# A change to a kernel

A Trainium2 kernel in raw Bass. Each change is traced through the code before it is run; then its result is given, and at the end why.

## The inputs

From the reference program:

~~~python
D_MODEL = 1024
BATCH = 1
SEQ = 512
DEPTH = 1
N_META = 16
BLOCK = 128
WINDOW = 128
HEAD_DIM = 64
A_HEADS = D_MODEL // 256
A_V_DIM = 2 * HEAD_DIM
A_WIDTH = A_HEADS * A_V_DIM
B_HEADS = D_MODEL // 128
B_KV_HEADS = max(1, B_HEADS // 4)
B_GROUP = B_HEADS // B_KV_HEADS
B_WIDTH = B_HEADS * HEAD_DIM
D_FF = -(-8 * D_MODEL // (3 * 256)) * 256
EPS = 1e-6
QA_W = A_HEADS * 2 * HEAD_DIM
KA_W = A_HEADS * 2 * HEAD_DIM
VA_W = A_WIDTH
QB_W = B_WIDTH
KB_W = B_KV_HEADS * HEAD_DIM
VB_W = B_KV_HEADS * HEAD_DIM
GATE_W = D_MODEL
PROJ_W = QA_W + KA_W + VA_W + QB_W + KB_W + VB_W + 2 * GATE_W
DEPTH_2 = 2
N_A_LAYERS = (DEPTH_2 + 1) // 2
N_C_LAYERS = DEPTH_2 // 2
D_FF_2 = 4 * D_MODEL
NEG = -1e30
CONV_WIDTH = D_MODEL // 2
CONV_GROUPS = 8
CONV_K = 3
MLA_HEADS = 8
MLA_NOPE = 64
MLA_ROPE = 32
MLA_V = 64
MLA_KV_RANK = 256
MLA_Q_RANK = 3 * MLA_KV_RANK
ROPE_THETA = 10000.0
MLA_Q_BLOCK = 128
A_IN = 3 * CONV_WIDTH + MLA_Q_RANK + MLA_KV_RANK + MLA_ROPE
NSA_HEADS = 16
def setup_inputs(seed=0):
    out = dict(first_inputs(seed))
    for name, value in second_inputs(seed + 1).items():
        if name != "x":
            out[name + "_2"] = value
    return out
def setup_inputs(seed=0):
    import zlib
    import numpy as np
    out = dict(_drawn_inputs(seed))
    spreads = {}
    factors = {'subln_gain': 3.862,
     'sink_logits': 8.0,
     'a_q_norm_2': 8.0,
     'a_kv_norm_2': 4.289,
     'c_cmp_pe_k_2': 8.0}
    for name, (base, spread) in spreads.items():
        noise = np.random.default_rng([zlib.crc32(name.encode()), seed]).standard_normal(out[name].shape)
        drawn = base * np.exp(spread * noise) if base else spread * noise
        out[name] = __import__('jax').numpy.asarray(drawn.astype(out[name].dtype))
    for name, factor in factors.items():
        out[name] = (out[name] * factor).astype(out[name].dtype)
    return out
~~~

## The kernel

This version passes the check below. Parts that the changes do not touch are left out, as marked.

~~~python
from contextlib import ExitStack
import numpy as np
import concourse.bass as bass
from concourse import mybir
from concourse.alu_op_type import AluOpType as ALU
ACT = mybir.ActivationFunctionType
AX = mybir.AxisListType
F32 = mybir.dt.float32
F16 = mybir.dt.float16
BF16 = mybir.dt.bfloat16
P = 128
T = 512
NQ = T // P
M = 16
TM = T + M
D = 1024
KD = D // P
HD = 64
# ... lines 19 to 21 left out
KFF2 = FF2 // P
# ... lines 23 to 29 left out
MLA_SCALE = 96.0 ** -0.5
TPU = 8
# ... lines 32 to 34 left out
LOOK = 4
# ... lines 36 to 39 left out
        self.name, self.kind, self.n, self.k, self.width, self.o0, self.tau0 = name, kind, n, k, width, o0, tau0
# ... lines 41 to 44 left out
class Plan:
    def __init__(self):
# ... lines 47 to 49 left out
        for name, kind, n, k, width in STAGES:
# ... lines 51 to 63 left out
            else:
                for t in range(n):
                    for kk in range(k):
# ... lines 67 to 75 left out
                        if ends:
                            self.unit_ms[tau // TPU] = self.ms
                self.tau += k * width
                self.o += n
        self.n_units = -(-self.tau // TPU)
        self.r = {}
        at = 0
# ... lines 83 to 86 left out
        at = 0
# ... lines 88 to 91 left out
        at = 0
        for name, n in SQUARES:
            self.q[name] = at
            at += n
    def step(self, tau, width, last):
        ends = (tau + width) % TPU == 0
# ... lines 98 to 102 left out
            self.out_tau.append(tau)
            self.o += 1
        if ends:
            self.unit_ms[tau // TPU] = self.ms
        self.tau += width
STAGES = (
    [("qa", "T", 4, KD, 1), ("ka", "T", 4, KD, 1), ("va", "N", NQ, KD, 4), ("qb", "T", 4, KD, 1),
     ("kb", "T", 1, KD, 1), ("vb", "N", NQ, KD, 1)]
# ... lines 111 to 118 stand in the diff
       ("ck2", "T", 1, 1, 1), ("cv2", "T", 1, 1, 1), ("gt", "N", NQ, KD, 1),
# ... lines 120 to 130 stand in the diff
CAUSAL_NAT = (((3, 0, 0, 4 * P),), ((2, 0, 0, 3 * P), (0, 3 * P, 0, P)), ((1, 0, 0, 2 * P),))
CAUSAL_KEYS = (((0, 0, 0, 4 * P),), ((1, 0, P, 3 * P), (3, 3 * P, 3 * P, P)), ((2, 0, 2 * P, 2 * P),))
FULL = tuple(((n, 0, 0, T),) for n in range(NQ))
BAND = (((0, 0, 0, 2 * P), (3, 2 * P, 2 * P, 2 * P)), ((1, 0, 0, 3 * P),), ((2, 0, P, 3 * P),))
class Kind:
    def __init__(self, name, tiles, branches, pre, nat, keys, extra, rhs):
        self.name, self.tiles, self.branches, self.pre = name, tiles, branches, pre
        self.nat, self.keys, self.extra, self.rhs = nat, keys, extra, rhs
KINDS = {k.name: k for k in (Kind("diff", 4, 1, 1, FULL, FULL, True, "ya"), Kind("win", 4, 1, 1, BAND, BAND, True, "yb"),
                             Kind("mla", 4, 1, 0, CAUSAL_NAT, CAUSAL_KEYS, False, "ymla"),
# ... lines 141 to 143 left out
        self.kind, self.j, self.half, self.b = kind, j, half, b
# ... lines 145 to 171 left out
        self.c1, self.u1, self.lse1, self.y1 = c, u, lse, y
# ... lines 173 to 212 left out
def head_rows(half):
    return slice(half * HD, (half + 1) * HD)
# ... lines 215 to 219 left out
def const_columns():
# ... lines 221 to 225 left out
        at = sum(x.shape[1] for x in parts)
# ... lines 227 to 229 left out
    swap = np.zeros((P, P))
# ... lines 231 to 240 left out
    half = 16
# ... lines 242 to 251 left out
        for half in range(2):
# ... lines 253 to 259 left out
    for _ in range(3):
# ... lines 261 to 268 left out
        for half in range(2):
# ... lines 270 to 295 left out
    at = 0
# ... lines 297 to 301 left out
CONSTANTS, KEEP_TO = const_columns()
# ... lines 303 to 314 left out
def build_program(nc, x_in, stream, consts, params, aux, out):
    ctx = ExitStack()
    with ctx:
        def sb(name, shape, dt=F32):
            return ctx.enter_context(nc.sbuf_tensor(name, shape, dt))
        def sem(name):
            return ctx.enter_context(nc.semaphore(name))
# ... lines 322 to 325 left out
        xx = sb("xx", [P, KD, 2, TM], F16)
# ... lines 327 to 334 left out
        rsq = sb("rsq", [P, T])
        rnk = sb("rnk", [P, NQ])
        tmp = sb("tmp", [P, 4, T])
        src = sb("src", [P, 2, T])
        ident = sb("ident", [P, P])
        swap = sb("swap", [P, P])
# ... lines 341 to 366 left out
        ARENA = 20800
        arena = sb("arena", [P, ARENA])
        ar16 = arena[:, :].bitcast(F16)
        def view(at, shape, dt=F32):
            n = int(np.prod(shape))
            cols = n if dt == F32 else (n + 1) // 2
            assert at + cols <= ARENA, (at, shape)
            v = arena[:, at:at + n] if dt == F32 else ar16[:, 2 * at:2 * at + n]
            if len(shape) == 2:
                v = v.rearrange("p (a b) -> p a b", a=shape[0])
            if len(shape) == 3:
                v = v.rearrange("p (a b c) -> p a b c", a=shape[0], b=shape[1])
            return v, at + cols
# ... lines 380 to 383 left out
        k1d, at = view(0, [8, T], F16)
        k2d, at = view(at, [8, T], F16)
        qd0 = at
        q1d, at = view(at, [8, T], F16)
        q2d, at = view(at, [8, T], F16)
        vd, at = view(at, [2, NQ, T])
        vmd, at = view(at, [4, P])
        km1d, at = view(at, [8, KMW], F16)
        km2d, at = view(at, [8, KMW], F16)
        qw0 = at
        q1w, at = view(at, [8, T], F16)
        q2w, at = view(at, [8, T], F16)
        k1w, at = view(at, [2, T], F16)
        k2w, at = view(at, [2, T], F16)
        km1w, at = view(at, [2, KMW], F16)
        km2w, at = view(at, [2, KMW], F16)
        vw, at = view(at, [NQ, 3 * HD])
        vmw, at = view(at, [P])
        ya4, _ = view(qd0, [4, 2, T], F16)
        yb4, _ = view(qw0, [4, 2, T], F16)
        ya_, yb_ = ([a[:, :, x, :] for x in range(2)] for a in (ya4, yb4))
        mg, at = pair(0, [KD, T])
        ffh, at = pair(0, [KFF2, T])
        stage_c, _ = view(ARENA - KEEP_TO, [KEEP_TO])
# ... lines 408 to 414 stand in the diff
        vpad, _ = view(at, [2 + T])
        qrp4, at = view(at, [2, 2, T], F16)
        krp4, at = view(at, [2, T], F16)
        qrp = [qrp4[:, x, :, :] for x in range(2)]
        krp = [krp4[:, x, :] for x in range(2)]
        qm, at = view(at, [2, 8, T], F16)
        km, at = view(at, [2, 8, T], F16)
        MLA_END = at
        vz, at = view(0, [NQ, 2, 6 * HD])
        q1h, at = view(at, [2 * N_YC, T], F16)
        q2h, at = view(at, [2 * N_YC, T], F16)
        k1h, at = view(at, [2, 4, T], F16)
        k2h, at = view(at, [2, 4, T], F16)
        kc1, at = view(at, [4, KCW], F16)
        kc2, at = view(at, [4, KCW], F16)
        cbias, at = view(at, [NQ, T])
        z, cbt1 = pair(at, [4, T])
        cbias_t, _ = view(at, [4, T])
# ... lines 433 to 435 left out
        hid16 = sq[:, 1, 0:3 * HD].bitcast(F16)
        pe_s = [hid16[:, n * HD:(n + 1) * HD] for n in range(2)]
        hid = [hid16[:, (1 + n) * P:(2 + n) * P].rearrange("p (a b) -> p a b", a=2) for n in range(2)]
        m_att, _ = view(6080, [8, T])
        def values(t, kb):
            if t.kind.name == "diff":
                return vd[:, t.half, kb, t.j * P:(t.j + 1) * P]
            a = t.half * HD
            if t.kind.name == "win":
                return vw[:, kb, a:a + P]
            if t.kind.name == "mla":
                return vzm[:, kb, t.j, a:a + P]
            at = t.j // 4 * 3 * HD + a
# ... lines 449 to 480 left out
        def lse_pieces(t, n):
            a, _ = lse_rows_of(t)
# ... lines 483 to 486 left out
        pT = ctx.enter_context(nc.psum_tensor("pT", [P, 2, 512], F32))
        pO = ctx.enter_context(nc.psum_tensor("pO", [P, 2, 512], F32))
# ... lines 489 to 498 left out
        evicted = sem("evicted")
# ... lines 500 to 504 left out
        norm_mm = sem("norm_mm")
# ... lines 506 to 527 left out
        rope_mm = sem("rope_mm")
        rope_done = sem("rope_done")
# ... lines 530 to 542 left out
        key_exped = sem("key_exped")
        unit_av = sem("unit_av")
        lse_ln = sem("lse_ln")
        lse_first = sem("lse_first")
        lse_split = sem("lse_split")
        lse_turned = sem("lse_turned")
        lse_rows = sem("lse_rows")
        S = PL.st
# ... lines 551 to 556 stand in the diff
            return pO[:, y % 2, :]
        def m_view(m, n):
            return m_att[:, n, :] if m == "mc" else xx32[:, n, 0:T]
        block = ctx.enter_context(nc.Block())
        @block.gpsimd
        def _(pool):
            pool.wait_ge(basics_ready, 1)
            def norm_power(name, meta=False):
                pool.wait_ge(mean_ready, NORM[name] + 1)
                if meta:
                    pool.tensor_tensor(rt[0:M, 1, NQ:NQ + 1], rt[0:M, 0, NQ:NQ + 1], half_neg[0:M, 0:1], ALU.pow)
                pool.tensor_tensor(rt[:, 1, 0:NQ], rt[:, 0, 0:NQ], half_neg[:, 0:NQ], ALU.pow).then_inc(rstd_ready, 1)
            norm_power("x0", meta=True)
# ... lines 570 to 586 left out
            assert filled[0] == ZERO_WIN
            norm_power("x1")
            norm_power("x2")
            norm_power("xb")
            pool.wait_ge(mm_done, PL.out_ms[S["ffd"].o0 + KD - 1])
            pool.wait_ge(rstd_ready, NORM["xb"] + 1)
            for half, a in ((0, 96), (1, 0)):
                fill(qm[a:a + 32, :, half::2, :], 0.0)
# ... lines 595 to 602 stand in the diff
            norm_power("p2")
            norm_power("mc")
            norm_power("p3")
            norm_power("md")
        @block.tensor
        def _(pe):
            unit = [-1]
            def weights(tau, n=1):
                u = tau // TPU
# ... lines 612 to 614 left out
                a = (tau % TPU) * P
                return w_hi[:, u % WR, a:a + n * P], w_lo[:, u % WR, a:a + n * P]
            def bank_free(o):
                if o >= 4:
                    pe.wait_ge(evicted, o - 3)
            def out_T(s, j, rhs, n_cols=T, meta=None, rhs_wait=None):
                o = s.o0 + j
                bank_free(o)
                ps = pS[:, o % 4, 0:n_cols]
                for k in range(s.k):
                    if rhs_wait is not None:
                        pe.wait_ge(rhs_ready, rhs_wait + k + 1)
                    tau = s.tile(j, k)
                    wh, wl = weights(tau)
                    ah, al = rhs(0, k), rhs(1, k)
                    f, l = k == 0, k == s.k - 1
                    if meta is not None:
                        mps, mr = meta
                        pe.matmul(mps, wh, mr(0, k), start=f, stop=False)
                        pe.matmul(mps, wh, mr(1, k), start=False, stop=False)
                        pe.matmul(mps, wl, mr(0, k), start=False, stop=l)
                    pe.matmul(ps, wh, ah, start=f, stop=False)
                    pe.matmul(ps, wh, al, start=False, stop=False)
                    mm = pe.matmul(ps, wl, ah, start=False, stop=l)
                    if (tau, 0) in PL.marks:
                        mm.then_inc(mm_done, 1)
            def out_N(s, lhs, meta=None):
                w = s.width * P
                for t in range(NQ):
                    bank_free(s.o0 + t)
                    ps = pS[:, (s.o0 + t) % 4, 0:w]
                    a = slice(t * P, (t + 1) * P)
                    for k in range(s.k):
                        tau = s.tile(0, k)
                        wh, wl = weights(tau, s.width)
                        f, l = k == 0, k == s.k - 1
                        if meta is not None and t == 0:
                            pe.matmul(meta, lhs(0, k)[:, T:TM], wh, start=f, stop=False)
                            pe.matmul(meta, lhs(0, k)[:, T:TM], wl, start=False, stop=False)
                            pe.matmul(meta, lhs(1, k)[:, T:TM], wh, start=False, stop=l)
                        pe.matmul(ps, lhs(0, k)[:, a], wh, start=f, stop=False)
                        pe.matmul(ps, lhs(0, k)[:, a], wl, start=False, stop=False)
                        mm = pe.matmul(ps, lhs(1, k)[:, a], wh, start=False, stop=l)
                        if (tau, t) in PL.marks:
                            mm.then_inc(mm_done, 1)
# ... lines 660 to 678 left out
            def norm_sum(name, meta=False):
                pe.wait_ge(sq_summed, PL.q[name] + dict(SQUARES)[name])
                if meta:
                    pe.matmul(pO[0:M, 1, 4:5], acc[:, T:TM], ones[:, 0:1], start=True, stop=True)
                for t in range(NQ):
                    mm = pe.matmul(pO[:, 1, t:t + 1], acc[:, t * P:(t + 1) * P], ones[:, 0:1], start=True, stop=True)
                mm.then_inc(norm_mm, 1)
            def norm_spread(name, meta=False):
                pe.wait_ge(diag_ready, NORM[name] + 1)
                if meta:
                    pe.matmul(pO[:, 1, 8:8 + M], ones[0:M, :], diag[0:M, T:TM], start=True, stop=True)
                pe.matmul(pT[:, 1, :], ones[:, :], diag[:, 0:T], start=True, stop=True).then_inc(norm_wide, 1)
            def norm(name, meta=False):
                norm_sum(name, meta)
                norm_spread(name, meta)
# ... lines 694 to 779 left out
            def sum_squares(j):
                pe.wait_ge(y_squared, j + 1)
                pe.matmul(pT[:, 1, :], ones[:, :], sq[:, 0, 0:T], start=True, stop=True).then_inc(y_summed, 1)
            def attention(run):
# ... lines 784 to 801 left out
                unit_values(run.u1 - 2)
                unit_values(run.u1 - 1)
            def of(a):
                return lambda q, k: a[q][:, k, 0:T]
            xr = of(xa)
# ... lines 807 to 809 left out
            lead(S["qa"], "x0")
            pe.wait_ge(rs_ready, 1)
            for j in range(4):
                out_T(S["ka"], j, xr, meta=(pT[:, 0, j * M:(j + 1) * M], xm))
            out_N(S["va"], full, meta=pT[0:M, 1, :])
            for j in range(4):
                out_T(S["qb"], j, xr)
            out_T(S["kb"], 0, xr, meta=(pO[:, 1, 0:M], xm))
            out_N(S["vb"], full, meta=pO[0:M, 0, 0:P])
            pe.wait_ge(tables_ready, 1)
            pe.wait_ge(evicted, S["vb"].o0 + NQ)
# ... lines 821 to 824 left out
            for n in range(KD):
                out_T(S[f"mrg_ga{n}"], 0, xr)
                out_T(S[f"mrg_gb{n}"], 0, xr)
                if n == 0:
                    pe.wait_ge(rhs_ready, PL.r["mrg"])
                out_T(S[f"mrg_a{n}"], 0, of(ya_))
                out_T(S[f"mrg_b{n}"], 0, of(yb_))
            for j in range(KD):
                out_T(S["wo"], j, of(mg), rhs_wait=None if j else PL.r["mrg"])
            lead(S["ffgu"], "x1")
            for j in range(LEAD, 2 * KFF1):
                out_T(S["ffgu"], j, xr)
            for j in range(KD):
                out_T(S["ffd"], j, of(ffh), rhs_wait=None if j else PL.r["ff"])
            norm("x2")
# ... lines 840 to 874 stand in the diff
                out_T(S["awo"], j, of(mx))
            norm("ma")
            def mlp(lay, p_in, h, m):
                lead(S[f"up{lay}"], p_in)
                for j in range(LEAD, KFF2):
                    out_T(S[f"up{lay}"], j, xr)
                for j in range(KD):
                    out_T(S[f"dn{lay}"], j, of(ffh), rhs_wait=None if j else PL.r[h])
                norm(m)
            mlp(0, "p1", "h0", "mb")
            lead(S["kvc"], "p2")
            for j in range(2):
                out_T(S["ks"], j, xr)
            pe.wait_ge(rhs_ready, PL.r["ks"])
            for c, name in enumerate(("ck1", "cv1")):
                s = S[name]
                bank_free(s.o0)
                ps = pS[:, s.o0 % 4, 0:2 * NCMP].rearrange("p (a n) -> p a n", a=2)
                bs = pO[:, c, 0:1]
# ... lines 894 to 907 left out
            for j in range(8):
                out_T(S["q2"], j, xr)
            for j in range(2):
                out_T(S["kw"], j, xr)
            out_N(S["vv"], full)
            out_T(S["ck2"], 0, lambda q, k: hid[q][:, 0, 0:2 * NCMP], n_cols=2 * NCMP, rhs_wait=PL.r["hid"])
# ... lines 914 to 925 left out
            pe.wait_ge(evicted, S["gt"].o0 + NQ)
# ... lines 927 to 935 left out
        def _(act):
# ... lines 937 to 946 left out
            def out_of(s, j=0):
                split_hi(PL.out_tau[s.o0 + j], most=splits(s, j))
            def hi(r, dst, a, scale=1.0):
                act.activation(dst, a, ACT.Identity, scale=scale).then_inc(rhs_hi, 1)
            def hi_parts(name, dst):
                for n, (a, j) in enumerate(dst):
                    out_of(S[name], n)
                    act.wait_ge(evicted, S[name].o0 + n + 1)
# ... lines 955 to 959 left out
            def norm_copy(name, after_mm=True, meta=False, to=None):
                act.wait_ge(norm_wide, NORM[name] + 1)
                f = 1.0 / WS if after_mm else 1.0
                to = rs if to is None else to
                if meta:
                    act.activation(to[:, T:TM], pO[:, 1, 8:8 + M], ACT.Copy, scale=f)
                act.activation(to[:, 0:T], pT[:, 1, :], ACT.Copy, scale=f).then_inc(rs_ready, 1)
            def head_parts(name, j, dst):
                out_of(S[name], j)
                act.wait_ge(evicted, S[name].o0 + j + 1)
                for half in range(2):
                    rows = head_rows(half)
                    ins = act.activation(dst(half)[rows], src[rows, j % 2, :], ACT.Identity)
                ins.then_inc(rhs_hi, 1)
# ... lines 974 to 984 left out
            def key_exp(t, i):
# ... lines 986 to 989 left out
                else:
                    act.wait_ge(key_scored, u + 1)
                    a = pS[:, u % 3, :]
                    if i < len(t.keys):
                        _, c0, _, n = t.keys[i][-1]
# ... lines 995 to 1024 left out
            def y_power(t):
# ... lines 1026 to 1028 left out
                act.activation(sq[:, 1, 0:T], pT[:, 1, :], ACT.Ln, scale=1.0 / P, bias=eps_col[:, :]).then_inc(y_log, 1)
# ... lines 1030 to 1090 left out
            attention(RUNS["mix"], {"diff": ya_, "win": yb_}, S["mrg_ga0"].tau0)
            for n in range(KD):
                for c, name in enumerate(("ga", "gb")):
                    s = S[f"mrg_{name}{n}"]
                    out_of(s)
                    act.wait_ge(evicted, s.o0 + 1)
# ... lines 1097 to 1100 left out
                hi(PL.r["mrg"] + n, mg[0][:, n, :], src[:, n % 2, :], 0.5 / WS)
            for n in range(KD):
                out_of(S["wo"], n)
                act.wait_ge(evicted, S["wo"].o0 + n + 1)
                square(PL.q["x1"] + n, X[:, n, 0:T])
                hi(PL.r["x1"] + n, xa[0][:, n, 0:T], X[:, n, 0:T], pcol("g_ffn", n))
            norm_copy("x1")
            for n in range(KFF1):
                out_of(S["ffgu"], 2 * n)
                act.wait_ge(evicted, S["ffgu"].o0 + 2 * n + 1)
# ... lines 1111 to 1113 left out
                hi(PL.r["ff"] + n, ffh[0][:, n, :], src[:, n % 2, :])
            for n in range(KD):
                out_of(S["ffd"], n)
                act.wait_ge(evicted, S["ffd"].o0 + n + 1)
                square(PL.q["x2"] + n, X[:, n, 0:T])
            norm_copy("x2", after_mm=False)
            for n in range(KD):
                act.wait_ge(computed, PL.s["xb"] + n + 1)
                hi(PL.r["xb"] + n, xa[0][:, n, 0:T], X[:, n, 0:T], pcol("g_pre0", n))
                square(PL.q["xb"] + n, X[:, n, 0:T])
            norm_copy("xb")
            for n in range(4):
                for j in range(3):
# ... lines 1127 to 1156 stand in the diff
                for n in range(KD):
                    out_of(s, n)
                    act.wait_ge(evicted, s.o0 + n + 1)
                    square(PL.q[m] + n, m_view(m, n))
                norm_copy(m, after_mm=False)
                if p_name is None:
                    return
                for n in range(KD):
                    act.wait_ge(computed, PL.s[p_name] + n + 1)
                    hi(PL.r[p_name] + n, xa[0][:, n, 0:T], X[:, n, 0:T], pcol(g_in, n))
                    square(PL.q[p_name] + n, X[:, n, 0:T])
            def mlp(lay, p_in, h):
                norm_copy(p_in)
                for n in range(KFF2):
                    out_of(S[f"up{lay}"], n)
                    act.wait_ge(computed, PL.s[h] + n + 1)
                    hi(PL.r[h] + n, ffh[0][:, n, :], src[:, n % 2, :])
            post_norm(S["awo"], "ma", "g_mpre0", "p1")
            mlp(0, "p1", "h0")
            post_norm(S["dn0"], "mb", "g_pre1", "p2")
            norm_copy("p2")
            for j in range(4):
                out_of(S["kvc"], j)
                act.wait_ge(evicted, S["kvc"].o0 + j + 1)
                hi(PL.r["z"] + j, z[0][:, j, :], src[:, j % 2, :])
            hi(PL.r["pe"], pe_s[0], pcol("pe", 0, 64))
            for j in range(2):
                head_parts("ks", j, lambda half: k1h[:, 0, group_of(4 * j, half), :])
            for c, name in enumerate(("ck1", "cv1")):
# ... lines 1186 to 1190 left out
                hi(PL.r["hid"] + c, hid[0][:, c, 0:2 * NCMP], src[:, c, 0:2 * NCMP], 0.5)
            for j in range(8):
                head_parts("q2", j, lambda half: q1h[:, 2 * j + half, :])
            for j in range(2):
                head_parts("kw", j, lambda half: k1h[:, 1, group_of(4 * j, half), :])
# ... lines 1196 to 1211 left out
        def _(dve):
# ... lines 1213 to 1215 left out
            def formed(s, j):
                split_lo(PL.out_tau[s.o0 + j], look=0)
                dve.wait_ge(mm_done, PL.out_ms[s.o0 + j])
            def link(ins):
                chain[0] += 1
                return ins.then_inc(dve_chain, 1)
# ... lines 1222 to 1231 left out
            def out_of(s, j=0):
                o = s.o0 + j
                split_lo(PL.out_tau[o], most=splits(s, j))
                dve.wait_ge(mm_done, PL.out_ms[o])
                return pS[:, o % 4, :]
            def lo(r, dst, a, h, scale=1.0):
                last_lo[0] = r + 1
                dve.wait_ge(rhs_hi, r + 1)
                dve.scalar_tensor_tensor(out=dst, in0=a, scalar=scale, in1=h, op0=ALU.mult,
                                         op1=ALU.subtract).then_inc(rhs_ready, 1)
            def add_square(name, k, n=T):
                q = PL.q[name] + k
                dve.wait_ge(squared, q + 1)
                if k == 0:
                    dve.tensor_copy(acc[:, 0:n], sq[:, q % 2, 0:n]).then_inc(sq_summed, 1)
                else:
                    dve.wait_ge(sq_summed, q)
                    dve.tensor_tensor(acc[:, 0:n], acc[:, 0:n], sq[:, q % 2, 0:n], ALU.add).then_inc(sq_summed, 1)
            def norm_rstd(name, n=D, meta=False, to=None):
                dve.wait_ge(norm_mm, NORM[name] + 1)
                if meta:
                    link(dve.tensor_scalar(rt[0:M, 0, NQ:NQ + 1], pO[0:M, 1, 4:5], 1.0 / n, EPS, ALU.mult, ALU.add))
                dve.tensor_scalar(rt[:, 0, 0:NQ], pO[:, 1, 0:NQ], 1.0 / n, EPS, ALU.mult, ALU.add).then_inc(mean_ready, 1)
                dve.wait_ge(rstd_ready, NORM[name] + 1)
                for t in range(NQ):
                    ins = dve.tensor_scalar(diag[:, t * P:(t + 1) * P], ident[:, :], rt[:, 1, t:t + 1], None, ALU.mult)
                if meta:
                    ins = dve.tensor_scalar(diag[0:M, T:TM], ident[0:M, 0:M], rt[0:M, 1, NQ:NQ + 1], None, ALU.mult)
                ins.then_inc(diag_ready, 1)
                if meta:
                    link(dve.tensor_scalar(rn[0:M, NQ:NQ + 1], rt[0:M, 1, NQ:NQ + 1], 1.0 / WS, None, ALU.mult))
                if to is not None:
                    link(dve.tensor_scalar(to[:, 0:NQ], rt[:, 1, 0:NQ], 1.0 / WS, None, ALU.mult))
            def norm_done(name):
                dve.wait_ge(rs_ready, NORM[name] + 1)
                sync()
            def norm(name, **kw):
                norm_rstd(name, **kw)
                norm_done(name)
            def evict(s, j, dst, r=rs):
                ps = out_of(s, j)
                dve.tensor_tensor(dst, ps, r[:, 0:T], ALU.mult).then_inc(evicted, 1)
            def evict_scaled(s, j, dst, f, r=rs):
                ps = out_of(s, j)
                dve.scalar_tensor_tensor(out=dst, in0=ps, scalar=f, in1=r[:, 0:T], op0=ALU.mult,
                                         op1=ALU.mult).then_inc(evicted, 1)
            def evict_N(s, t, dst, w, rcol):
                ps = out_of(s, t)
                dve.tensor_scalar(dst, ps[:, 0:w], rcol, None, ALU.mult).then_inc(evicted, 1)
            def parts_of(name, dst, f=1.0, rcol=None, r=rs):
                s, r0 = S[name], PL.r[name]
                for n in range(len(dst) + 1):
                    if n < len(dst):
# ... lines 1285 to 1289 left out
                        to = src[:, n % 2, 0:w]
# ... lines 1291 to 1297 left out
                        ins.then_inc(evicted, 1)
# ... lines 1299 to 1303 left out
            def moved(s, j):
                dve.wait_ge(evicted, s.o0 + j + 1)
# ... lines 1306 to 1317 left out
            def head_parts(name, n, hi_, lo_, again=None, f=1.0, r=rs):
                s, r0 = S[name], PL.r[name]
                for j in range(n + 1):
                    if j < n:
                        ps = out_of(s, j)
                        if last_lo[0]:
                            dve.wait_ge(rhs_ready, last_lo[0])
                        dve.scalar_tensor_tensor(out=src[:, j % 2, :], in0=ps, scalar=f, in1=r[:, 0:T], op0=ALU.mult,
                                                 op1=ALU.mult).then_inc(evicted, 1)
                    if j:
                        moved(s, j - 1)
                        head_lo(r0 + j - 1, lambda half: hi_(j - 1, half), lambda half: lo_(j - 1, half),
                                again and (lambda half: again(j - 1, half)), j - 1)
# ... lines 1331 to 1409 left out
            def cmp_bias(t):
# ... lines 1411 to 1414 left out
                dve.tensor_tensor(src[:, t.j % 2, :], pS[:, u % 3, :], cbias_t[:, t.j // 2, :], ALU.add).then_inc(cmp_biased, 1)
# ... lines 1416 to 1444 left out
            def lse_to_rows(t):
                dve.wait_ge(lse_turned, t.lse + 1)
                a, q = lse_rows_of(t)
                dve.tensor_copy(q, pT[:, 1, :].bitcast(F16)[a:a + 32, 0:T]).then_inc(lse_rows, 1)
# ... lines 1449 to 1526 left out
            dve.tensor_copy(swap[:, :], table("swap"))
# ... lines 1528 to 1533 left out
            dve.tensor_scalar(nsink[:, :], pcol("sink", 0, 8), -1.0, None, ALU.mult).then_inc(tables_ready, 1)
# ... lines 1535 to 1573 left out
            for t in range(NQ):
                ps = out_of(S["vb"], t).rearrange("p (a d) -> p a d", d=HD)[:, 0:2, :]
                dve.tensor_scalar(vw[:, t, :].rearrange("p (a d) -> p a d", d=HD)[:, 0::2, :], ps, rn[:, t:t + 1], None,
                                  ALU.mult).then_inc(evicted, 1)
            sync()
            attention(RUNS["mix"], {"diff": ya_, "win": yb_}, S["mrg_ga0"].tau0)
            for n in range(KD):
                for c, name in enumerate(("ga", "gb")):
                    evict(S[f"mrg_{name}{n}"], 0, tmp[:, c, :])
                for c, name in enumerate(("a", "b")):
# ... lines 1584 to 1586 left out
                    dve.scalar_tensor_tensor(out=tmp[:, 2 + c, :], in0=tmp[:, c, :], scalar=1.0, in1=ps, op0=ALU.add,
                                             op1=ALU.mult).then_inc(evicted, 1)
                moved(s, 0)
                dve.tensor_tensor(src[:, n % 2, :], tmp[:, 2, :], tmp[:, 3, :], ALU.add).then_inc(computed, 1)
                lo(PL.r["mrg"] + n, mg[1][:, n, :], src[:, n % 2, :], mg[0][:, n, :], 0.5 / WS)
            def residual(s, n, f):
                ps = out_of(s, n)
                dve.scalar_tensor_tensor(out=X[:, n, 0:T], in0=ps, scalar=f, in1=X[:, n, 0:T], op0=ALU.mult,
                                         op1=ALU.add).then_inc(evicted, 1)
# ... lines 1596 to 1603 left out
            for n in range(KFF1):
                evict(s, 2 * n, tmp[:, 0, :])
                evict(s, 2 * n + 1, tmp[:, 2, :])
# ... lines 1607 to 1610 left out
                dve.tensor_tensor(src[:, n % 2, :], tmp[:, 3, :], tmp[:, 2, :], ALU.mult).then_inc(computed, 1)
                lo(PL.r["ff"] + n, ffh[1][:, n, :], src[:, n % 2, :], ffh[0][:, n, :])
            for n in range(KD + 1):
                if n < KD:
                    residual(S["ffd"], n, 0.5 / WS)
                if n:
                    add_square("x2", n - 1)
            norm("x2")
            for n in range(KD + 1):
                if n < KD:
                    dve.scalar_tensor_tensor(out=X[:, n, 0:T], in0=X[:, n, 0:T], scalar=pcol("g_fin", n),
                                             in1=rs[:, 0:T], op0=ALU.mult, op1=ALU.mult).then_inc(computed, 1)
                if n:
                    lo(PL.r["xb"] + n - 1, xa[1][:, n - 1, 0:T], X[:, n - 1, 0:T], xa[0][:, n - 1, 0:T], pcol("g_pre0", n - 1))
                    add_square("xb", n - 1)
            norm("xb")
            link(dve.memset(vpad[:, 0:2], 0.0))
            s = S["cv"]
            for n in range(4):
                evict(s, 3 * n, tmp[:, 0, :])
                evict(s, 3 * n + 1, tmp[:, 1, :])
                moved(s, 3 * n + 1)
                link(dve.tensor_tensor(vpad[:, 2:2 + T], tmp[:, 0, :], tmp[:, 1, :], ALU.mult))
                sync()
                link(dve.tensor_scalar(tmp[:, 2, :], vpad[:, 2:2 + T], pcol("conv", 3 * n + 2), None, ALU.mult))
                for c in (1, 0):
                    sync()
                    link(dve.scalar_tensor_tensor(out=tmp[:, 2, :], in0=vpad[:, c:c + T], scalar=pcol("conv", 3 * n + c),
                                                  in1=tmp[:, 2, :], op0=ALU.mult, op1=ALU.add))
                evict(s, 3 * n + 2, tmp[:, 0, :])
                sync()
# ... lines 1642 to 1687 stand in the diff
                    if n < KD:
                        ps = out_of(s, n)
                        dve.tensor_scalar(m_view(m, n), ps, 1.0 / WS, None, ALU.mult).then_inc(evicted, 1)
                    if n:
                        add_square(m, n - 1)
                norm(m)
                for n in range(KD + 1):
                    if n < KD:
                        link(dve.scalar_tensor_tensor(out=tmp[:, n % 2, :], in0=m_view(m, n), scalar=pcol(g_post, n),
# ... lines 1697 to 1699 left out
                    if n and g_in is not None:
                        lo(PL.r[next_] + n - 1, xa[1][:, n - 1, 0:T], X[:, n - 1, 0:T], xa[0][:, n - 1, 0:T], pcol(g_in, n - 1))
                        add_square(next_, n - 1)
            def mlp(lay, p_in, h, m):
                norm(p_in)
                s = S[f"up{lay}"]
                for n in range(KFF2 + 1):
                    if n < KFF2:
                        evict(s, n, tmp[:, n % 2, :])
                        moved(s, n)
                        dve.scalar_tensor_tensor(out=src[:, n % 2, :], in0=tmp[:, n % 2, :], scalar=0.0,
                                                 in1=tmp[:, n % 2, :], op0=ALU.max, op1=ALU.mult).then_inc(computed, 1)
                    if n:
                        lo(PL.r[h] + n - 1, ffh[1][:, n - 1, :], src[:, (n - 1) % 2, :], ffh[0][:, n - 1, :])
            post_norm(S["awo"], "ma", "g_post0", "p1", "g_mpre0")
            mlp(0, "p1", "h0", "mb")
            post_norm(S["dn0"], "mb", "g_mpost0", "p2", "g_pre1")
            norm("p2", to=rn)
            for j in range(4):
                evict(S["kvc"], j, src[:, j % 2, :])
                lo(PL.r["z"] + j, z[1][:, j, :], src[:, j % 2, :], z[0][:, j, :])
            lo(PL.r["pe"], pe_s[1], pcol("pe", 0, 64), pe_s[0])
            link(dve.memset(kc1, 0.0))
            for g in range(4):
                link(dve.memset(kc2[head_rows(g % 2), g, :], 0.0))
# ... lines 1725 to 1728 left out
            for c, name in enumerate(("ck1", "cv1")):
# ... lines 1730 to 1732 left out
                dve.tensor_scalar(tmp[:, 0, 0:nc2], ps[:, 0:nc2], 1.0 / WS, cst[:, c:c + 1], ALU.mult,
                                  ALU.add).then_inc(evicted, 1)
# ... lines 1735 to 1749 left out
            for t in range(NQ):
                ps = out_of(S["vv"], t).rearrange("p (c d) -> p c d", d=2 * HD)
                for half in range(2):
                    to = vz[:, t, :, :].rearrange("p b (g d) -> p (b g) d", g=2)[:, :, 2 * HD * half:2 * HD * half + HD]
# ... lines 1754 to 1756 left out
                ins.then_inc(evicted, 1)
# ... lines 1758 to 1772 left out
            ins.then_inc(evicted, 1)
            ps = out_of(S["cv2"], 0)
            for gp in range(2):
                for blk in range(4):
                    g = 2 * gp + blk % 2
                    ins = dve.tensor_scalar(vcz[blk * NCP:blk * NCP + NCMP, 2 * gp + blk // 2, blk % 2 * HD:(blk % 2 + 1) * HD],
                                            ps[0:NCMP, g * HD:(g + 1) * HD], 1.0 / WS, None, ALU.mult)
                    if gp == 0 or blk < 3:
                        link(ins)
            ins.then_inc(evicted, 1)
            for t in range(NQ):
                evict_N(S["gt"], t, gates[:, t, :], 48, rn[:, t:t + 1])
            for t in range(NQ):
                moved(S["gt"], t)
# ... lines 1787 to 1790 left out
            attention(RUNS["nsa"], {"nsa": [x[:, :, 0:T] for x in xa]}, S["cwo"].tau0)
# ... lines 1792 to 1795 left out
        def _(sp):
# ... lines 1797 to 1801 left out
            def units(lo, hi):
                rounds = (hi - lo) // RAW
                if rounds > 1:
                    with sp.Fori(0, rounds) as i:
                        for u in range(lo, lo + RAW):
                            sp.wait_ge(lo_split, i * RAW + (u - RAW + 1))
                            sp.dma_start(w_raw[:, u % RAW, :], stream[bass.ds(i * RAW + u, 1), :, :].rearrange("o p w -> (o p) w")).then_inc(raw_loaded[u % RAW], 16)
                    lo += rounds * RAW
                for u in range(lo, hi):
                    sp.wait_ge(lo_split, u - RAW + 1)
                    sp.dma_start(w_raw[:, u % RAW, :], stream[u]).then_inc(raw_loaded[u % RAW], 16)
            for half in range(2):
                rows = aux_part(half)
                a, b = AUX_AT["dq"]
# ... lines 1816 to 1833 stand in the diff
                    a = 32 if r % 2 else HD
                    sp.dma_start(qm[a:a + 32, :, 4 * j + r, :], qrp4[32 * r:32 * r + 32, :, j, :]).then_inc(rope_laid, 16)
            u2 = S["q2"].tau0 // TPU
            units(ur, u2)
            sp.wait_ge(mm_done, PL.out_ms[S["kvc"].o0 - 1])
            a, b = CONST["cmpbias"]
            sp.dma_start(cbias.rearrange("p a b -> p (a b)"), consts[:, a:b]).then_inc(cbias_loaded, 16)
# ... lines 1841 to 1849 left out
            u3 = S["vv"].tau0 // TPU
            units(u2, u3)
            sp.wait_ge(mm_done, PL.out_ms[S["cv1"].o0])
            a, b = CONST["cmpbias_t"]
            sp.dma_start(cbias_t.rearrange("p a b -> p (a b)"), consts[:, a:b]).then_inc(cbias_t_loaded, 16)
            units(u3, PL.n_units)
# ... lines 1856 to 1860 left out
def pack_stream(i):
# ... lines 1862 to 1865 left out
    s["qb"] = qb.reshape(D, 2, 4, HD).transpose(0, 2, 1, 3).reshape(D, 512)
    for n in range(KD):
        cols = slice(n * P, (n + 1) * P)
        s[f"mrg_ga{n}"], s[f"mrg_gb{n}"] = ga[:, cols], gb[:, cols]
        wb = i["w_branch_b"][0].reshape(2, 4, HD, D).transpose(1, 0, 2, 3).reshape(512, D)
# ... lines 1871 to 1878 left out
    s["kr"] = np.tile(a[:, 2560:2592], (1, 4))
# ... lines 1880 to 1946 left out
~~~

## The check

Each version is built for the chip and then run in the instruction-level simulator with its race detector on. The run must end, and the outputs must be finite and agree with the reference within bounds. A version can fail by a data race, a semaphore race, a deadlock, NaN or inf, wrong values, a read of memory that it has not written, or a refusal by the build. The simulator fills memory that was never written with NaN and refuses most reads of bytes that still belong to an earlier tile.

## Change 1, to the kernel above

~~~diff
--- before.py
+++ after.py
@@ -111,8 +111,8 @@
     + [x for n in range(KD) for x in ((f"mrg_ga{n}", "T", 1, KD, 1), (f"mrg_gb{n}", "T", 1, KD, 1),
                                       (f"mrg_a{n}", "T", 1, 4, 1), (f"mrg_b{n}", "T", 1, 4, 1))]
     + [("wo", "T", KD, KD, 1), ("ffgu", "T", 2 * KFF1, KD, 1), ("ffd", "T", KD, KFF1, 1),
-       ("cv", "T", 12, KD, 1), ("cq", "T", 6, KD, 1), ("ckv", "T", 2, KD, 1), ("kr", "T", 1, KD, 1),
-       ("qn", "T", 4, 6, 1), ("qr", "T", 2, 6, 1), ("kn", "T", 4, 2, 1), ("vm", "N", NQ, 2, 4),
+       ("cv", "T", 12, KD, 1), ("ckv", "T", 2, KD, 1), ("kr", "T", 1, KD, 1), ("cq", "T", 6, KD, 1),
+       ("kn", "T", 4, 2, 1), ("vm", "N", NQ, 2, 4), ("qr", "T", 2, 6, 1), ("qn", "T", 4, 6, 1),
        ("awo", "T", KD, KD, 1), ("up0", "T", KFF2, KD, 1), ("dn0", "T", KD, KFF2, 1),
        ("kvc", "T", 4, KD, 1), ("ks", "T", 2, KD, 1), ("ck1", "T", 1, CL, 1), ("cv1", "T", 1, CL, 1),
        ("q2", "T", 8, KD, 1), ("kw", "T", 2, KD, 1), ("vv", "N", NQ, KD, 4),
@@ -120,11 +120,11 @@
        ("cwo", "T", KD, KD, 1), ("up1", "T", KFF2, KD, 1), ("dn1", "T", KD, KFF2, 1)]
 )
 RHS = [("x0", 8), ("qa", 4), ("ka", 4), ("qb", 4), ("kb", 1), ("ya", 4), ("yb", 4), ("mrg", 8), ("x1", 8), ("ff", KFF1), ("xb", 8), ("conv", 4),
-       ("cq", 6), ("ckv", 2), ("qn", 4), ("kr", 1), ("kn", 4), ("qr", 2), ("ymla", 4), ("p1", 8), ("h0", KFF2), ("p2", 8), ("z", 4), ("pe", 1),
+       ("ckv", 2), ("cq", 6), ("kr", 1), ("kn", 4), ("qr", 2), ("qn", 4), ("ymla", 4), ("p1", 8), ("h0", KFF2), ("p2", 8), ("z", 4), ("pe", 1),
        ("ks", 2), ("hid", 2), ("q2", 8), ("kw", 2), ("ynsa", 8), ("p3", 8), ("h1", KFF2)]
 SRC = [("mrg", 8), ("ff", KFF1), ("xb", 8), ("conv", 4), ("p1", 8), ("h0", KFF2), ("p2", 8), ("hid", 2),
        ("p3", 8), ("h1", KFF2), ("out", 8)]
-SQUARES = [("x0", 8), ("x1", 8), ("x2", 8), ("xb", 8), ("cq", 6), ("ckv", 2), ("ma", 8), ("p1", 8),
+SQUARES = [("x0", 8), ("x1", 8), ("x2", 8), ("xb", 8), ("ckv", 2), ("cq", 6), ("ma", 8), ("p1", 8),
            ("mb", 8), ("p2", 8), ("mc", 8), ("p3", 8), ("md", 8)]
 NORM = {n: i for i, (n, _) in enumerate(SQUARES)}
 PL = Plan()
@@ -408,7 +408,8 @@
         cos, at = view(0, [T])
         sin, at = view(at, [T])
         mx, at = pair(at, [KD, T])
-        vzm, _ = view(at, [NQ, 4, 3 * HD])
+        vzm = xx[:, :, :, :].rearrange("p a b c -> p (a b c)").bitcast(F32)[:, 0:NQ * 12 * HD].rearrange(
+            "p (a b c) -> p a b c", a=NQ, b=4)
         cqs, at = pair(at, [6, T])
         cks, at = pair(at, [2, T])
         qr, at = view(at, [3, T])
@@ -551,6 +552,8 @@
         def pcol(name, k=0, n=1):
             a = PARAM[name][0]
             return par[:, a + k:a + k + n]
+        def rope_bank(n):
+            return (pT, pO, pT)[n][:, 0, :]
         def nat_bank(c):
             return pT[:, 0, :] if c % 2 else pS[:, 3, :]
         def y_bank(y):
@@ -595,8 +598,8 @@
                 fill(km[a:a + 32, 0, half::2, :], 8.0)
                 fill(km[a:a + 32, 1, half::2, :], 0.0)
             assert filled[0] == ZERO_MLA
+            norm_power("ckv")
             norm_power("cq")
-            norm_power("ckv")
             norm_power("ma")
             norm_power("p1")
             norm_power("mb")
@@ -840,35 +843,40 @@
             lead(S["cv"], "xb")
             for j in range(LEAD, 12):
                 out_T(S["cv"], j, xr)
-            for j in range(6):
-                out_T(S["cq"], j, xr)
-            out_T(S["ckv"], 0, xr)
-            norm_sum("cq")
-            out_T(S["ckv"], 1, xr)
+            for j in range(2):
+                out_T(S["ckv"], j, xr)
             out_T(S["kr"], 0, xr)
-            norm_spread("cq")
+            norm_sum("ckv")
+            out_T(S["cq"], 0, xr)
+            norm_spread("ckv")
             def rope(n, o):
                 pe.wait_ge(evicted, o + 1)
-                if n:
-                    pe.wait_ge(rope_done, n)
-                pe.matmul(pT[:, 0, :], swap[:, :], qr[:, (2, 0, 1)[n], :], start=True, stop=True).then_inc(rope_mm, 1)
+                if n == 2:
+                    pe.wait_ge(rope_done, 1)
+                pe.matmul(rope_bank(n), swap[:, :], qr[:, (2, 0, 1)[n], :], start=True, stop=True).then_inc(rope_mm, 1)
             pe.wait_ge(tables_ready, 1)
-            for j in range(4):
-                out_T(S["qn"], j, of(cqs), rhs_wait=None if j else PL.r["cq"])
             rope(0, S["kr"].o0)
+            for j in range(1, 6):
+                out_T(S["cq"], j, xr)
+            pe.wait_ge(rhs_ready, PL.r["ckv"] + 2)
             for j in range(2):
-                out_T(S["qr"], j, of(cqs))
-            out_T(S["kn"], 0, of(cks), rhs_wait=PL.r["ckv"])
-            norm("ckv")
+                out_T(S["kn"], j, of(cks))
+            norm_sum("cq")
+            for j in range(2, 4):
+                out_T(S["kn"], j, of(cks))
+            norm_spread("cq")
+            out_N(S["vm"], lambda q, k: cks[q][:, k, :])
+            out_T(S["qr"], 0, of(cqs), rhs_wait=PL.r["cq"])
+            out_T(S["qr"], 1, of(cqs))
+            rope(1, S["qr"].o0)
+            out_T(S["qn"], 0, of(cqs))
+            rope(2, S["qr"].o0 + 1)
             for j in range(1, 4):
-                out_T(S["kn"], j, of(cks))
-            rope(1, S["qr"].o0)
-            rope(2, S["qr"].o0 + 1)
-            out_N(S["vm"], lambda q, k: cks[q][:, k, :])
-            pe.wait_ge(evicted, S["vm"].o0 + NQ)
-            pe.wait_ge(rhs_ready, PL.r["qr"] + 2)
+                out_T(S["qn"], j, of(cqs))
             pe.wait_ge(zeroed, ZERO_MLA)
             pe.wait_ge(rope_laid, 16 * 12)
+            pe.wait_ge(evicted, S["qn"].o0 + NQ)
+            pe.wait_ge(rhs_ready, PL.r["qn"] + 4)
             attention(RUNS["mla"])
             pe.wait_ge(rhs_ready, PL.r["p1"])
             for j in range(KD):
@@ -1127,30 +1135,31 @@
                     out_of(S["cv"], 3 * n + j)
                 act.wait_ge(computed, PL.s["conv"] + n + 1)
                 hi(PL.r["conv"] + n, mx[0][:, n, :], src[:, n % 2, :])
-            for name, n_, dst in (("cq", 6, cqs), ("ckv", 2, cks)):
+            for name, n_, dst in (("ckv", 2, cks), ("cq", 6, cqs)):
                 for n in range(n_):
                     out_of(S[name], n)
                     act.wait_ge(evicted, S[name].o0 + n + 1)
                     square(PL.q[name] + n, src[:, n % 2, :])
                     hi(PL.r[name] + n, dst[0][:, n, :], src[:, n % 2, :], pcol("g_" + name, n))
-            out_of(S["kr"], 0)
-            norm_copy("cq", to=rsq)
-            for j in range(4):
-                head_parts("qn", j, lambda half: qm[:, 0, 2 * j + half, :])
+                    if name == "cq" and n == 0:
+                        norm_copy("ckv", to=rsq)
+                if name == "ckv":
+                    out_of(S["kr"], 0)
             act.wait_ge(rope_done, 1)
             hi(PL.r["kr"], krp[0], qr[:, 2, :])
             for j in range(2):
+                head_parts("kn", j, lambda half: km[:, 0, 2 * j + half, :])
+            norm_copy("cq")
+            for j in range(2, 4):
+                head_parts("kn", j, lambda half: km[:, 0, 2 * j + half, :])
+            for t in range(NQ):
+                out_of(S["vm"], t)
+            for j in range(2):
                 out_of(S["qr"], j)
-            out_of(S["kn"], 0)
-            act.wait_ge(evicted, S["kn"].o0)
-            norm_copy("ckv", to=rsq)
-            for j in range(4):
-                head_parts("kn", j, lambda half: km[:, 0, 2 * j + half, :])
-            for j in range(2):
                 act.wait_ge(rope_done, 2 + j)
                 hi(PL.r["qr"] + j, qrp[0][:, j, :], qr[:, j, :])
-            for t in range(NQ):
-                out_of(S["vm"], t)
+            for j in range(4):
+                head_parts("qn", j, lambda half: qm[:, 0, 2 * j + half, :])
             act.preload_act_table_set("natural_log_exp_and_others")
             attention(RUNS["mla"], {"mla": [mx[0][:, 4:8, :], mx[1][:, 4:8, :]]}, S["awo"].tau0)
             def post_norm(s, m, g_in=None, p_name=None):
@@ -1642,46 +1651,50 @@
                 moved(s, 3 * n + 2)
                 dve.tensor_tensor(src[:, n % 2, :], tmp[:, 2, :], tmp[:, 0, :], ALU.mult).then_inc(computed, 1)
                 lo(PL.r["conv"] + n, mx[1][:, n, :], src[:, n % 2, :], mx[0][:, n, :])
-            for name, n_, dst in (("cq", 6, cqs), ("ckv", 2, cks)):
-                for n in range(n_):
-                    evict(S[name], n, src[:, n % 2, :])
-                    if name == "ckv" and n == 0:
-                        dve.wait_ge(norm_mm, NORM["cq"] + 1)
-                    add_square(name, n)
-                    lo(PL.r[name] + n, dst[1][:, n, :], src[:, n % 2, :], dst[0][:, n, :], pcol("g_" + name, n))
-                    if name == "ckv" and n == 0:
-                        norm_rstd("cq", n=768)
-            evict(S["kr"], 0, qr[:, 2, :])
-            norm_done("cq")
+            def latent(name, n, dst):
+                evict(S[name], n, src[:, n % 2, :])
+                if name == "cq" and n == 0:
+                    dve.wait_ge(norm_mm, NORM["ckv"] + 1)
+                add_square(name, n)
+                lo(PL.r[name] + n, dst[1][:, n, :], src[:, n % 2, :], dst[0][:, n, :], pcol("g_" + name, n))
             def rope(n):
                 if n == 0:
                     dve.wait_ge(table_loaded, 32)
                 a = qr[:, (2, 0, 1)[n], :]
                 dve.wait_ge(rope_mm, n + 1)
                 link(dve.tensor_tensor(tmp[:, 0, :], a, cos, ALU.mult))
-                link(dve.tensor_tensor(tmp[:, 1, :], pT[:, 0, :], sin, ALU.mult))
+                link(dve.tensor_tensor(tmp[:, 1, :], rope_bank(n), sin, ALU.mult))
                 sync()
                 dve.tensor_tensor(a, tmp[:, 0, :], tmp[:, 1, :], ALU.add).then_inc(rope_done, 1)
-            head_parts("qn", 4, lambda j, half: qm[:, 0, 2 * j + half, :], lambda j, half: qm[head_rows(half), 1, 2 * j + half, :],
-                       None, MLA_SCALE, rsq)
-            rope(0)
+            for n in range(2):
+                latent("ckv", n, cks)
+            evict(S["kr"], 0, qr[:, 2, :])
+            norm_rstd("ckv", n=256, to=rnk)
+            for n in range(6):
+                latent("cq", n, cqs)
+                if n == 1:
+                    rope(0)
             lo(PL.r["kr"], krp[1], qr[:, 2, :], krp[0])
-            for j in range(2):
-                evict_scaled(S["qr"], j, qr[:, j, :], MLA_SCALE, rsq)
-            norm("ckv", n=256, to=rnk)
+            norm_done("ckv")
+            norm_rstd("cq", n=768)
+            link(dve.memset(vzm[:, :, :, HD:2 * HD], 0.0))
             head_parts("kn", 4, lambda j, half: km[:, 0, 2 * j + half, :], lambda j, half: km[head_rows(half), 1, 2 * j + half, :],
                        None, 1.0, rsq)
-            rope(1)
-            rope(2)
-            for j in range(2):
-                lo(PL.r["qr"] + j, qrp[1][:, j, :], qr[:, j, :], qrp[0][:, j, :])
-            link(dve.memset(vzm[:, :, :, HD:2 * HD], 0.0))
             for t in range(NQ):
                 ps = out_of(S["vm"], t).rearrange("p (j a d) -> p j a d", j=4, a=2)
                 for half in range(2):
                     ins = dve.tensor_scalar(vzm[:, t, :, 2 * half * HD:(2 * half + 1) * HD], ps[:, :, half, :], rnk[:, t:t + 1], None,
                                             ALU.mult)
                 ins.then_inc(evicted, 1)
+            norm_done("cq")
+            for j in range(2):
+                evict_scaled(S["qr"], j, qr[:, j, :], MLA_SCALE)
+            for j in range(2):
+                moved(S["qr"], j)
+                rope(1 + j)
+                lo(PL.r["qr"] + j, qrp[1][:, j, :], qr[:, j, :], qrp[0][:, j, :])
+            head_parts("qn", 4, lambda j, half: qm[:, 0, 2 * j + half, :], lambda j, half: qm[head_rows(half), 1, 2 * j + half, :],
+                       None, MLA_SCALE)
             attention(RUNS["mla"], {"mla": [mx[0][:, 4:8, :], mx[1][:, 4:8, :]]}, S["awo"].tau0)
             def post_norm(s, m, g_post, next_, g_in=None):
                 for n in range(KD + 1):
@@ -1816,18 +1829,20 @@
                 sp.dma_start(q2d[rows, half::2, :], aux[:, a:b].rearrange("p (a b) -> p a b", a=4)).then_inc(aux_d_loaded, 16)
                 a, b = AUX_AT["dk"]
                 sp.dma_start(k2d[rows, half::2, :], aux[:, a:b].unsqueeze(1).broadcast_to([HD, 4, T])).then_inc(aux_d_loaded, 16)
-            u1 = S["kr"].tau0 // TPU
+            u1 = S["cv"].tau0 // TPU + 8
             units(RAW, u1)
             sp.wait_ge(mm_done, PL.out_ms[S["cv"].o0 - 1])
             for name, v in (("cos", cos), ("sin", sin)):
                 a, b = CONST[name]
                 sp.dma_start(v, consts[:, a:b]).then_inc(table_loaded, 16)
-            ur = S["qr"].tau0 // TPU + 8
-            units(u1, ur)
+            uk = S["kn"].tau0 // TPU + LOOK
+            units(u1, uk)
             sp.wait_ge(rhs_ready, PL.r["kr"] + 1)
             for half, a in ((0, HD), (1, 32)):
                 for x in range(2):
                     sp.dma_start(km[a:a + 32, x, half::2, :], krp4[a:a + 32, x, :].unsqueeze(1).broadcast_to([32, 4, T])).then_inc(rope_laid, 16)
+            ur = S["qr"].tau0 // TPU + 2 + LOOK
+            units(uk, ur)
             for j in range(2):
                 sp.wait_ge(rhs_ready, PL.r["qr"] + j + 1)
                 for r in range(4):
~~~

### Trace

1. The diff in order.
   - STAGES, RHS and SQUARES: the order becomes ckv, kr, cq, kn, vm, qr, qn. This moves tau, output numbers and thresholds.
   - `vzm`: leaves the arena for an F32 view of `xx`.
   - `rope_bank`: pT bank 0, pO bank 0, pT bank 0.
   - gpsimd: `norm_power("ckv")` before cq.
   - PE: new order of outputs, norms and ropes, and new waits before attention.
   - ACT: ckv, kr, cq, kn, vm, qr, qn, with `norm_copy` moved; the qr loop now holds both `out_of` and the rope wait.
   - DVE: `latent`, ropes, kn, vm, qr, qn reordered.
   - SP: the limits u1, uk, ur change.

2. Do the shapes and tile alignment hold? `xx` has 8*2*528 = 8448 F16 = 4224 F32 columns, and `vzm` takes 4*12*64 = 3072. The old `vzm, _` did not advance `at`, so the arena layout is unchanged. cv.tau0 = 144+192+64+352+176 = 928. Relative to it, ckv is 96..111, kr 112..119, cq 120..167, kn 168..175, vm 176..183, qr 184..195, qn 196..219. The width-4 vm tiles start at 176 and 180 and stay in one unit. awo starts at 220 as before. This closes.

3. Is `xx` still read as xa when `vzm` is written? The last xa reader is cq 5. PE issues `norm_sum("cq")` after it, and the Trainium skill's TensorE page states that matmuls complete in program order. DVE runs `norm_rstd("cq")`, which waits on `norm_mm`, before `memset(vzm...)`. The "ma" write to `xx32` waits on awo's `mm_done`, and awo follows attention on PE. Columns 64..127 come from the memset; 0..63 and 128..191 come from the vm evictions. All are written before PE passes `evicted` for qn. Closed.

4. PSUM. Ropes 0 and 2 use pT bank 0, and rope 2 waits for `rope_done` 1. Rope 1 uses pO bank 0, while the norms use pO bank 1 and pT bank 1. Attention waits for `rhs_ready` at qn+4, and DVE reaches that only after both ropes. In `rope`, only one input of the multiply is in PSUM. No collision follows.

5. The norms.
   - ckv: PE sums after kr, DVE builds diag, PE spreads after cq 0, ACT copies to `rsq` after cq 0.
   - DVE overwrites `acc` for cq only after `norm_mm` of ckv.
   - `norm_done("ckv")` precedes the cq diag, so diag is free.
   - ACT writes `rs` for cq only after `norm_wide`, which follows `diag_ready`, hence every cq eviction that reads `rs`. kn uses `rsq`; qr and qn use `rs` after `norm_done("cq")`.
   - `rnk` is linked and then synced in `norm_done("ckv")`.
   - Pool's order matches NORM.
   Closed.

6. Counters. DVE evicts ckv 0,1, kr, cq 0..5, kn 0..3, vm 0..3, qr 0,1, qn 0..3, the stage order. `lo` and `hi` both run ckv, cq, kr, kn, qr, qn, as in RHS. Both agree.

7. u1 = 116+8 = 124, so the tables are issued well before rope 0. uk = 137+4 = 141 loads units up to 140. cq 5 ends at tau 1095, unit 136, and 136+4 = 140. ur = 139+2+4 = 145 loads up to 144. qr 1 ends at tau 1123, unit 140, and 140+4 = 144. The limits fit a look-ahead of LOOK = 4 units at each `out_of`, so SP stops exactly where the splitters stop. Raw loading closes on that reading.

8. Does each splitter get what it needs from the other engine? A low part is raw minus the high part, so DVE's `split_lo` of a unit needs ACT's `split_hi` of it. Both are called from their engine's `out_of` with `PL.out_tau[o]` and `most=splits(s, j)`.
   - cq: ACT waits only for the eviction of n, then goes to n+1, so DVE's `out_of` for n+1 is served.
   - kn: ACT stops at `norm_copy("cq")` after kn 1. PE reaches that spread with kn 2,3 in unit 137, already split, and diag was made before kn on DVE. It proceeds.
   - vm: ACT does four `out_of` calls without a wait.

9. qr by hand. ACT, j = 0: `out_of(S["qr"], 0)` at tau 1117, unit 139, high parts up to 143; then `act.wait_ge(rope_done, 2 + j)`, that is 2. ACT's `out_of(S["qr"], 1)`, which would split unit 144, lies behind that wait. DVE: `evict_scaled(S["qr"], 0, ...)`, low parts up to 143; then `evict_scaled(S["qr"], 1, ...)`, whose `split_lo` looks from unit 140 to 144. It needs the high part of 144. DVE's `rope(1)`, which raises `rope_done` to 2, comes after both evictions.

10. Can anything else release this? `rope_done` is raised only by DVE's ropes, and rope 0 gave 1. Unit 144's high part comes only from ACT, which is at the wait. PE's `rope(1)` result does not move DVE, which is earlier in its own stream. The removed code called `out_of` for both qr outputs with no rope wait between them, so both high splits preceded the wait. The conv loop also makes its three `out_of` calls before waiting for `computed`. The cycle is ACT waits for rope 1, DVE waits for the high part of 144.

11. What could open the cycle: a shorter look-ahead for low parts than for high parts, or a `splits` value that leaves DVE nothing new at qr 1. The bodies of `split_hi`, `split_lo` and `splits` are left out. The printed `look=0` in `formed` shows a default that is not 0, and SP's limits show the high look-ahead is 4. If DVE's default is 4 as well, each qr output advances one unit and the cycle is certain.

12. Remaining places. rope 2's writes to `tmp` follow the `lo` of qr 0, which waits on `rhs_hi`, itself behind rope 1. PE's qn 0 needs unit 141, already split. The km and qm DMA rows 64..95 and 32..63 are disjoint from the zero fills. Nothing there.

13. Weighing. No race, stale read or wrong value was found. The one open fault is the ACT and DVE wait cycle at qr 1. It does not depend on timing, but it rests on equal look-ahead in the unprinted splitters. The forecast is a deadlock, with real doubt.

Verdict before the run: it deadlocks (chance of passing: 40 in 100).

### Result

The version deadlocked.

~~~text
DeadlockException: Deadlock detected!
simulate(): machine quiescent with 15 timeline(s) still parked — deadlock:
  Core 0: DVE waits for ACT, ACT waits for DVE.
  The program has branches, so an instruction said to be still to come may never run.
  Core 0: DVE is stuck at I-16900 (TensorScalarPtr, kernel.py:1238): hi_split (Sem112) is 144 and must be >= 145. ACT I-13192 (Activation, kernel.py:953) would
~~~

## Trying a fix

Steps 9 and 10 found it: `hi_split` (Sem112) at 144 means that high parts exist up to unit 143, and the DVE needs 145 for unit 144 at qr 1. ACT's split of that unit follows its `rope_done` wait. Both `out_of` calls must precede that wait.

~~~diff
--- before.py
+++ after.py
@@ -1157,4 +1157,5 @@
             for j in range(2):
                 out_of(S["qr"], j)
+            for j in range(2):
                 act.wait_ge(rope_done, 2 + j)
                 hi(PL.r["qr"] + j, qrp[0][:, j, :], qr[:, j, :])
~~~

ACT now splits unit 144 before it waits for rope 1, so the DVE can evict qr 1 and run the rope. SP issues the raw load of 144 before its qr wait, and PE's qn 0 in front of rope 2 needs only units 140 and 141. Unit 145 follows once both qr low parts are ready. The remaining risk is a fault in the later mla part or attention that the deadlock hid. Chance of passing: 84 in 100.

The patched version passed the check.

The run confirms that moving the second qr `out_of` before the rope waits ends the deadlock, and that no other fault appears; a chip was not used. The patch cures the fault. It gives up only that ACT could form qr 0's high part before splitting unit 144; the rest of the change stays. Unit 144's early load and the split's independence of the ropes rest partly on left-out splitters.

## Why change 1 failed

The rule comes from the code: each engine's stream is in order, so a producing call placed behind a wait cannot serve anything that another engine must do before it satisfies that wait. Before the change, ACT called `out_of` for both qr outputs in a loop of their own, ahead of every wait for ropes 1 and 2.

The cycle does not depend on timing, so a chip would hang too; the Trainium skill's page on debugging hangs lists unsatisfiable semaphore waits as a cause.

The trace in hindsight. The forecast of a deadlock was right, and steps 9 and 10 decided it. Step 1 gives one order for STAGES, RHS and SQUARES, but RHS has cq before kr, as step 6 says; nothing rested on it. Step 8 is false at "ACT waits only for the eviction of n, then goes to n+1": after cq 0 it also runs `norm_copy("ckv", to=rsq)`, which waits for `norm_wide`. No cycle arises there, since `diag_ready` precedes cq 0 on DVE and the spread needs only cq 0 on PE. Steps 7, 9 and 11 rested on the left-out splitters; the counts in the message agree with a look-ahead of four units at qr on both engines, which closes the doubt in steps 11 and 13. The printed message breaks off before it names the wait that holds ACT; that it is the wait for `rope_done` 2 is read from the code, and the patch bears it out. The patched version passed with `ur` unchanged, which agrees with step 7's limit there.

To carry over. When a change reorders calls or merges loops on one engine, list the producing calls that now fall behind a wait, and check whether the engine that satisfies the wait needs one of them earlier in its own stream, shared weight look-ahead included.
